# A change to a kernel

A Trainium2 kernel in raw Bass. Each change is traced through the code before it is run; then its result is given, and at the end why.

## The inputs

From the reference program:

~~~python
D_MODEL = 1024
BATCH = 1
SEQ = 256
DEPTH = 2
CHUNK = 64
MEM_LEN = 256
POOL_GROUPS = 4
POOL_WINDOWS = (2, 4, 8, 16)
POOL_WIDTH = D_MODEL // 2
POOL_GC = POOL_WIDTH // POOL_GROUPS
N_HEADS = 8
HEAD_DIM = 64
ATTN_WIDTH = N_HEADS * HEAD_DIM
IDX_HEADS = 8
IDX_DIM = 64
TOPK_MAX = 256
Q_BLOCK = 128
ATTN_SCALE = HEAD_DIM ** -0.5
IDX_W_SCALE = (IDX_DIM ** -0.5) * (IDX_HEADS ** -0.5)
MEM_HEADS = 4
MEM_HEAD_DIM = 128
MEM_WIDTH = MEM_HEADS * MEM_HEAD_DIM
MEM_SCALE = MEM_HEAD_DIM ** -0.5
N_BRANCH = 3
REL_BUCKETS = 32
REL_MAX_DIST = 1024
EPS = 1e-6
NEG = -1e30
IN_SPLITS = (POOL_WIDTH, POOL_WIDTH,
             ATTN_WIDTH, ATTN_WIDTH, ATTN_WIDTH, ATTN_WIDTH,
             IDX_HEADS * IDX_DIM, IDX_DIM, IDX_HEADS,
             MEM_WIDTH, MEM_WIDTH,
             N_BRANCH * D_MODEL)
IN_COLS = sum(IN_SPLITS)
DEPTH_2 = 1
N_META = 16
META_PAD = (-N_META) % CHUNK
DN_HEADS = 8
DN_DK = 128
DN_DV = 128
DN_QK = DN_HEADS * DN_DK
DN_VW = DN_HEADS * DN_DV
def setup_inputs(seed=0):
    out = dict(first_inputs(seed))
    for name, value in second_inputs(seed + 1).items():
        if name != "x":
            out[name + "_2"] = value
    return out
def setup_inputs(seed=0):
    import zlib
    import numpy as np
    out = dict(_drawn_inputs(seed))
    spreads = {}
    factors = {'pool_scale': 4.281,
     'mem_norm_g': 8.0,
     'norm1_w_2': 2.824,
     'dn_norm_w_2': 37.203,
     'norm2_w_2': 13.901,
     'final_norm_w_2': 8.267}
    for name, (base, spread) in spreads.items():
        noise = np.random.default_rng([zlib.crc32(name.encode()), seed]).standard_normal(out[name].shape)
        drawn = base * np.exp(spread * noise) if base else spread * noise
        out[name] = __import__('jax').numpy.asarray(drawn.astype(out[name].dtype))
    for name, factor in factors.items():
        out[name] = (out[name] * factor).astype(out[name].dtype)
    return out
~~~

## The kernel

This version passes the check below. Parts that the changes do not touch are left out, as marked.

~~~python
import math
from contextlib import ExitStack
import numpy as np
import concourse.bass as bass
from concourse import mybir
from concourse.alu_op_type import AluOpType as ALU
ACT = mybir.ActivationFunctionType
AX = mybir.AxisListType.X
F32 = mybir.dt.float32
F32R = mybir.dt.float32r
BF16 = mybir.dt.bfloat16
P = 128
D = 1024
KT = D // P
S = 256
NM = 16
T = NM + S
LAYERS = 2
# ... lines 19 to 31 left out
SLOTS = 4
BLK = KT * P
AHEAD = 2
RAW_SLOTS = 8
MEM_GROUPS = 4
LAYER_GROUPS = 20
ACT_EVACS = 52
# ... lines 39 to 41 left out
G_CONV, G_SC = 73, 73 + 24 * 5
G_COLS = G_SC + 8 * 3
DN = 8
C = 64
STEPS = 5
TP = STEPS * C
PADS = TP - T
# ... lines 49 to 52 left out
G2 = MEM_GROUPS + LAYERS * LAYER_GROUPS
G_U, G_BR, G_WO, G_GU, G_DOWN = G2 + 6, G2 + 18, G2 + 22, G2 + 24, G2 + 35
E2 = LAYERS * ACT_EVACS
# ... lines 56 to 60 left out
DN_SCALE = P ** -0.5
UNITS = 8
H_PITCH = 384
LAYER0_AT, LAYER1_AT, OUT_AT, GATE_UP_AT = 112, 112, 112, 112
PRE = 3
# ... lines 66 to 71 stand in the diff
            return scope.enter_context(nc.sbuf_tensor(name, shape, dt))
        def sem(name):
            return ctx.enter_context(nc.semaphore(name))
        stream_ps = [ctx.enter_context(nc.psum_tensor(f"stream_ps{s}", [P, 512], F32)) for s in range(SLOTS)]
        free_all = ctx.enter_context(nc.psum_tensor("free_ps", [P, 4, 512], F32))
        free_ps = [free_all[:, i, :] for i in range(4)]
        xT = sb("xT", [P, KT, T])
        with ExitStack() as first_h:
            h_hi, h_lo = (sb(n, [P, KT, T], F32R, first_h) for n in ("h_hi", "h_lo"))
            wide = sb("wide", [P, KT, T], scope=first_h)
# ... lines 82 to 88 stand in the diff
        w_lo_all = sb("w_lo", [P, SLOTS, KT, P], F32R)
        w_hi, w_lo = ([w[:, s, :, :] for s in range(SLOTS)] for w in (w_hi_all, w_lo_all))
        cst = sb("cst", [P, 2 * P])
        ident, ones = cst[:, 0:P], cst[:, P:2 * P]
        gains = sb("gains", [P, G_COLS])
        rstd = sb("rstd", [P, T])
# ... lines 95 to 146 left out
        with ExitStack() as two:
# ... lines 148 to 150 left out
            wide2 = sb("wide2", [P, KT, T], scope=two)
            cx = sb("cx", [P, KT, T + 2], scope=two)
            bcv = sb("bcv", [P, S], scope=two)
            rstd_x = sb("rstd_x", [P, T], scope=two)
            gate_out = sb("gate_out", [P, S], scope=two)
            with ExitStack() as dn:
                qkvT = sb("qkvT", [P, 3, DN, TP], scope=dn)
                decay = sb("decay", [P, STEPS * DN, C], scope=dn)
                with ExitStack() as conv:
                    st_raw = sb("st_raw", [P, RAW_SLOTS, T + 4], scope=conv)
                    var_x, mean_h = (sb(n, [P, T], scope=conv) for n in ("var_x", "mean_h"))
                    k_sq = sb("k_sq", [P, DN, T], scope=conv)
                    wba = sb("wba", [P, KT, 4 * DN], scope=conv)
# ... lines 164 to 170 stand in the diff
                lvl = sb("lvl", [P, 4, DN, C], scope=dn)
                n1 = sb("n1", [P, 2, 4, C // 2], scope=dn)
                xy = sb("xy", [P, 2, 2, 4, C], scope=dn)
                vb = sb("vb", [P, DN, P], scope=dn)
                kT_rows = sb("kT_rows", [P, DN, P], scope=dn)
                state = sb("state", [P, 2, DN, P], scope=dn)
                with ExitStack() as early:
                    x_hi, x_lo = (sb(n, [P, KT, T], F32R, early) for n in ("x_hi", "x_lo"))
                kqs = sb("kqs", [P, DN, 6, C], scope=dn)
                sc = sb("sc", [P, 6 * DN], scope=dn)
                at = sb("at", [P, 2, DN, C], scope=dn)
# ... lines 182 to 190 left out
        sz = xT[:, :, 0:S]
# ... lines 192 to 195 left out
        tri, tri_swap, after, rows_f, rows_b, same = (mat(i) for i in range(6))
# ... lines 197 to 201 left out
        hi_ready, lo_ready, blk_done, act_evac, dve_evac = (
            sem(n) for n in ("hi_ready", "lo_ready", "blk_done", "act_evac", "dve_evac"))
# ... lines 204 to 221 left out
        grow_out, grow_in, e_ready, decay_ready = (sem(n) for n in ("grow_out", "grow_in", "e_ready", "decay_ready"))
        zeros_ready, conv_done, l2sq_ready, l2_done, l2_used, l2rs_ready, l2_ready, x_out, x_back = (
            sem(n) for n in ("zeros_ready", "conv_done", "l2sq_ready", "l2_done", "l2_used", "l2rs_ready", "l2_ready", "x_out", "x_back"))
        dn_staged, dnv_staged, kkq_done, kkq_used, l_ready, lvl_ready, at_ready, vk_done, vk_used, vT_used, vdec_ready, ks_done, r_ready = (
            sem(n) for n in ("dn_staged", "dnv_staged", "kkq_done", "kkq_used", "l_ready", "lvl_ready", "at_ready", "vk_done", "vk_used", "vT_used", "vdec_ready",
# ... lines 227 to 237 left out
        held = sem("held")
# ... lines 239 to 250 left out
        def split_hi(act, G, s):
            act.wait_ge(w_in[s], 16 * (G + 1))
            act.wait_ge(blk_done, 4 * G + s + 1)
            nc.scalar.activation(w_hi[s][:, :, :], raw[:, s, :].rearrange("p (k n) -> p k n", k=KT),
                                 ACT.Copy).then_inc(hi_ready, 1)
        def split_lo(dve, G, s):
            dve.wait_ge(hi_ready, 4 * G + s + 1)
            nc.vector.tensor_tensor(w_lo[s][:, :, :], raw[:, s, :].rearrange("p (k n) -> p k n", k=KT),
                                    w_hi[s][:, :, :].bitcast(F32), ALU.subtract).then_inc(lo_ready, 1)
        def ahead(split, eng, G, s):
            split(eng, G + (s + AHEAD) // SLOTS, (s + AHEAD) % SLOTS)
# ... lines 262 to 268 left out
        def block_cols(pe, G, s, free, free_at, r_hi, r_lo, parts=None, at=None):
# ... lines 270 to 280 left out
        def first_blocks(pe, G, free, free_at, r_hi, r_lo, parts, count=2):
# ... lines 282 to 315 left out
        def evac(act, G, s, dst, func=ACT.Copy, scale=1.0):
# ... lines 317 to 341 left out
        def add_squares(pool, sq, ready, at, sums, count=KT):
# ... lines 343 to 368 left out
        def _(sp):
            first = 8 * LAYERS
            order = list(range(first, first + 8)) + list(range(0, first)) + list(range(first + 8, 4 * a["groups"] + AHEAD))
            for n, at in enumerate(order):
# ... lines 373 to 376 left out
                sp.dma_start(raw[:, s, :], a["stream"][at]).then_inc(w_in[s], 16)
# ... lines 378 to 395 left out
        def _(pool):
# ... lines 397 to 402 left out
            pool.dma_start(hankel[:, :, :], bass.AP(rel_dram.tensor, 0, [[1, P], [512, HEADS], [1, S]])).then_inc(hankel_in, 16)
# ... lines 404 to 406 left out
            for l in range(0, LAYERS):
                E0 = SLOTS + ACT_EVACS * l
                def mask_heads(hp):
                    at = masked[:, hp % 2, :, :]
# ... lines 411 to 413 left out
                    nc.gpsimd.tensor_tensor(at[:, :, P:3 * P], heads, both(slice(P, 3 * P)), ALU.add).then_inc(masked_ready, 1)
# ... lines 415 to 419 left out
                pool.wait_ge(act_evac, E0 + 24)
                src, dst = pu, sum_a
                for i in range(POOLG):
# ... lines 423 to 428 left out
                    src, dst = dst, (sum_b if dst is sum_a else sum_a)
# ... lines 430 to 442 left out
                for s in range(SLOTS):
                    pool.wait_ge(dve_evac, SLOTS + DVE_EVACS * l + 12 + s + 1)
                    mg = merged[:, 2 * s:2 * s + 2, :]
                    nc.gpsimd.tensor_tensor(mg, mg, soft[:, s % 2, :].rearrange("p (k n) -> p k n", k=2),
                                            ALU.add).then_inc(part_used, 1)
                if l == LAYERS - 1:
                    pool.wait_ge(mlo_ready, 4 * LAYERS)
                    nc.gpsimd.memset(rstd_x[:, 0:NM], 1.0)
                    nc.gpsimd.memset(var_x[:, 0:NM], 1.0)
                add_squares(pool, wideS, sq_ready, KT * (l + 1), sqsum_ready)
            pool.wait_ge(mlo_ready, 4 * LAYERS)
            for zeros in (st_raw[:, :, 0:2], st_raw[:, :, T + 2:], h32p[:, :, 0:PADS], qkvT[:, :, :, 0:PADS], cx[:, :, 0:1], cx[:, :, T + 1:]):
                op = nc.gpsimd.memset(zeros, 0.0)
            op.then_inc(zeros_ready, 1)
            grow_dram = a["gate_spill"].tensor
            pool.wait_ge(gsum_ready, 1)
# ... lines 459 to 467 stand in the diff
            for d in range(2):
                nc.gpsimd.tensor_copy(at[:, d, :, :], eye_c.unsqueeze(1).broadcast_to([P, DN, C]))
            pool.wait_ge(scal_ready, 1)
            nc.gpsimd.tensor_tensor(m_mask(META_LEVELS - 1), decay[:, (STEPS - 1) * DN:, m_tok],
                                    scal[:, STEPS - 1, 0:DN].unsqueeze(2).broadcast_to([P, DN, META]), ALU.mult)
            for level in range(META_LEVELS):
                if level in (0, META_LEVELS - 1):
                    nc.gpsimd.drain()
                op = nc.gpsimd.tensor_tensor(m_mask(level), m_mask(META_LEVELS - 1),
                                             col(5 + level)[:, m_tok].unsqueeze(1).broadcast_to([P, DN, META]), ALU.mult)
            op.then_inc(mask_decay_ready, 1)
            pool.wait_ge(l2_ready, 2)
            for t in range(0, GATE_STEPS):
                nc.gpsimd.drain()
                pool.wait_ge(r_ready, 2 * t + 1)
# ... lines 483 to 485 left out
                pool.wait_ge(vdec_ready, 2 * t + 1)
                pool.sem_inc(held, 1)
                nc.gpsimd.tensor_copy(sc[:, :], scal[:, bass.ds(t, 1), :].rearrange("p a n -> p (a n)")).then_inc(dn_staged, 1)
                for level in range(LEVELS):
                    if level == LEVELS - 1:
                        nc.gpsimd.drain()
                    for half in range(2):
# ... lines 493 to 497 left out
                        nc.gpsimd.tensor_tensor(lvl[:, lvl_slot(level), hs, :], lvl[:, 0, hs, :],
                                                col(5 + level).unsqueeze(1).broadcast_to([P, 4, C]), ALU.mult).then_inc(lvl_ready, 1)
# ... lines 500 to 526 left out
        def _(act):
            act.sem_inc(act_evac, SLOTS)
            act.dma_start(gains[:, :], a["gains"]).then_inc(gains_in, 16)
# ... lines 530 to 545 left out
            def split_mem_hi(l):
                for k in range(KT):
                    nc.scalar.activation(mem_hi[l][:, k, :], mem_raw[:, k, :], ACT.Copy, scale=gain_col(G_MEM, l)(k)).then_inc(memhi_ready, 1)
# ... lines 549 to 602 left out
            for l in range(0, LAYERS):
# ... lines 604 to 677 left out
                for br in range(0, 3):
                    for s in range(SLOTS):
                        ahead(split_hi, act, G + 15 + br, s)
                        if br == 2:
                            act.wait_ge(merged_ready, 4 * l + s + 1)
                            ks = slice(2 * s, 2 * s + 2)
                            nc.scalar.activation(hS_hi[l][:, ks, :], merged[:, ks, :], ACT.Copy, scale=0.5).then_inc(mhi_ready, 1)
                for n in range(KT):
# ... lines 686 to 689 left out
                    else:
                        if n == 0:
                            nc.scalar.activation(x_hi[:, :, 0:NM], h32t[:, :, 0:NM], ACT.Copy)
                        nc.scalar.activation(x_hi[:, n, NM:], xS[:, n, :], ACT.Copy, scale=both_gain[:, n:n + 1]).then_inc(uhi_ready, 1)
                    act.wait_ge(mlo_ready, 4 * l + 4)
                    nc.scalar.activation(wideS[:, n, :], xS[:, n, :], ACT.Square).then_inc(sq_ready, 1)
                    if l == LAYERS - 1:
                        if n == 0:
                            nc.scalar.activation(k_sq[:, :, 0:NM], xT[:, :, 0:NM], ACT.Square)
                        nc.scalar.activation(k_sq[:, n, NM:], xS[:, n, :], ACT.Square, scale=gain_col(G_FINAL)(n)).then_inc(xg_ready, 1)
# ... lines 700 to 710 left out
            nc.scalar.activation(var_x[:, NM:], var_x[:, NM:], ACT.Exp, scale=-1.0).then_inc(token_ready, 1)
# ... lines 712 to 714 left out
            nc.scalar.activation(mean_h[:, :], mean_h[:, :], ACT.Exp, scale=-0.5).then_inc(token_ready, 1)
# ... lines 716 to 721 left out
            def normalised_channels():
                for n in range(KT):
# ... lines 724 to 726 left out
                    nc.scalar.activation(qkvT[:, 0, n, PADS:], st_raw[:, n, 2:T + 2], ACT.Copy,
                                         scale=gains[:, G_CONV + 5 * n + 2:G_CONV + 5 * n + 3]).then_inc(act_evac, 1)
                    if n in (2, 3):
                        norm1_hi(n - 2)
                    if n == 4:
                        act.wait_ge(wba_in, 32)
                        nc.scalar.activation(ea[:, :], adt[:, 0:DN], ACT.Exp)
                    if n == 5:
# ... lines 735 to 751 stand in the diff
                return nc.scalar.activation(qkv, qkv, ACT.Silu)
            def l2_squares(i, half):
                if half == 0:
# ... lines 755 to 775 stand in the diff
            def factors():
                act.wait_ge(ba_done, 2)
                ba = free_ps[2][:, 0:STEPS * 2 * DN].rearrange("p (t n) -> p t n", t=STEPS)
                nc.scalar.activation(beta_t[:, :, :], ba[:, :, 0:DN], ACT.Tanh, scale=0.5).then_inc(th_ewu_ready, 1)
            def softplus():
                nc.scalar.preload_act_table_set(LOG_EXP)
                act.wait_ge(u_g_ready, 1)
                nc.scalar.activation(sp[:, :, :], sp[:, :, :], ACT.Exp)
                nc.scalar.drain()
                nc.scalar.activation(sp[:, :, :], sp[:, :, :], ACT.Ln, bias=ones[:, 0:1]).then_inc(th_ewu_ready, 1)
            def decay_sums():
                act.wait_ge(ba_done, 3)
                nc.scalar.activation(gcol[:, :], free_ps[2][:, 0:STEPS * DN], ACT.Copy)
                nc.scalar.activation(grow[:, :], free_ps[3][0:STEPS * DN, 0:P], ACT.Copy)
                nc.scalar.activation(exg[:, :, :, :], free_ps[2][:, 0:5 * STEPS * DN].rearrange("p (i t h) -> p i t h", i=5, t=STEPS),
# ... lines 791 to 805 stand in the diff
                act.wait_ge(blk_done, SLOTS + 4 * G + s + 1)
                act.sem_inc(held, 1)
                nc.scalar.activation(gate_out[:, :], stream_ps[s % 2][:, 0:S], ACT.Tanh, scale=0.5).then_inc(act_evac, 1)
# ... lines 809 to 832 stand in the diff
            def meta_n1(level):
                act.wait_ge(meta_done, M_N1(level))
# ... lines 835 to 846 stand in the diff
            meta_n1(3)
            meta_unit(3)
            act.wait_ge(meta_done, M_STATE)
            nc.scalar.activation(state[:, 0, :, :], free_all[:, 0:2, :].rearrange("p b (h n) -> p (b h) n", h=4), ACT.Copy).then_inc(s_ready, 2)
            act.sem_inc(gate_stored, 16)
            def step(t):
                def fill(block):
                    j, evacs = PRE + t, E2 + 24 + 2 * PRE + 6 * t
                    G = G_U + PRE + 2 * t
# ... lines 856 to 860 left out
                act.sem_inc(held, 1)
                nc.scalar.activation(vs[:, :, 0, :], qkvT[:, 2, :, bass.ds(C * (t + 1), C)], ACT.Copy)
                nc.scalar.activation(vs[:, :, 1, :], qkvT[:, 2, :, bass.ds(C * (STEPS - 1) - C * t, C)], ACT.Copy).then_inc(dnv_staged, 1)
# ... lines 864 to 892 left out
            nc.scalar.activation(ys_hi[:, halves[0], :], cx[:, halves[0], NM + 1:T + 1], ACT.Copy).then_inc(yshi_ready, 1)
# ... lines 894 to 900 left out
            nc.scalar.activation(ys_hi[:, halves[1], :], cx[:, halves[1], NM + 1:T + 1], ACT.Copy).then_inc(yshi_ready, 1)
# ... lines 902 to 914 left out
            nc.scalar.activation(wideD, wideD, ACT.Exp, scale=-0.5).then_inc(ors_ready, 1)
# ... lines 916 to 922 left out
            def sum_hi(q):
                act.wait_ge(dve_evac, SLOTS + D2 + 24 + 2 * q + 2)
                ks = slice(2 * q, 2 * q + 2)
                nc.scalar.activation(hW_hi[:, ks, :], wideD[:, ks, :], ACT.Copy, scale=0.5).then_inc(mhi_ready, 1)
# ... lines 927 to 933 left out
            def squares(G, D_at):
                for w in range(0, 2):
                    for s in range(SLOTS):
# ... lines 937 to 939 left out
                        nc.scalar.activation(ys_hi[:, n, :], xS[:, n, :], ACT.Copy, scale=gain_col(G_NORM2)(n)).then_inc(vhi_ready, 1)
# ... lines 941 to 1000 left out
        def _(dve):
# ... lines 1002 to 1071 left out
            for l in range(0, LAYERS):
# ... lines 1073 to 1197 left out
                for br in range(0, 3):
                    for s in range(SLOTS):
# ... lines 1200 to 1204 left out
                        part = soft[:, s % 2, :].rearrange("p (k n) -> p k n", k=2)
# ... lines 1206 to 1211 left out
                        nc.vector.scalar_tensor_tensor(out=merged[:, ks, :] if br == 0 else part,
                                                       in0=gates[:, 8 * br + 2 * s:8 * br + 2 * s + 2, :], scalar=1.0,
                                                       in1=stream_ps[s][:, :].rearrange("p (k n) -> p k n", k=2),
                                                       op0=ALU.add, op1=ALU.mult).then_inc(dve_evac, 1)
                        if br == 2:
                            nc.vector.drain()
                            nc.vector.tensor_tensor(merged[:, ks, :], merged[:, ks, :], part, ALU.add).then_inc(merged_ready, 1)
# ... lines 1219 to 1228 left out
                for n in range(KT):
                    dve.wait_ge(blk_done, SLOTS + 4 * (G + 18) + n + 1)
                    nc.vector.tensor_tensor(xS[:, n, :], stream_ps[n % SLOTS][:, 0:S], xS[:, n, :], ALU.add).then_inc(dve_evac, 1)
# ... lines 1232 to 1258 left out
            def next_lo(b):
                ahead(split_lo, dve, G2 + b // SLOTS, b % SLOTS)
            def normalised(n):
                dve.wait_ge(blk_done, SLOTS + 4 * G2 + n + 1)
                nc.vector.tensor_tensor(st_raw[:, n, 2:T + 2], stream_ps[n % SLOTS][:, 0:T], rstd[:, :], ALU.mult).then_inc(st_ready, 1)
            def norm1_lo(half):
                dve.wait_ge(nhi_ready, 2 * LAYERS + half + 1)
                ks = slice(4 * half, 4 * half + 4)
                nc.vector.tensor_tensor(hT_lo[:, ks, :], h32t[:, ks, :], hT_hi[:, ks, :].bitcast(F32), ALU.subtract).then_inc(nlo_ready, 1)
            def taps(pair):
                i, n = pair // 4, 2 * (pair % 4)
                dve.wait_ge(act_evac, SLOTS + E2 + 2 * pair + 2)
                for tap in (0, 1, 3, 4):
                    for m in (n, n + 1):
                        acc = qkvT[:, i, m, PADS:]
                        op = nc.vector.scalar_tensor_tensor(out=acc, in0=st_raw[:, m, tap:tap + T],
                                                            scalar=gains[:, G_CONV + 40 * i + 5 * m + tap:G_CONV + 40 * i + 5 * m + tap + 1],
                                                            in1=acc, op0=ALU.mult, op1=ALU.add)
                        if tap == 4:
                            op.then_inc(conv_done, 1)
                    if tap < 4:
                        nc.vector.drain()
            dve.wait_ge(zeros_ready, 1)
# ... lines 1282 to 1284 left out
            nc.vector.tensor_tensor(mean_h[:, :], free_ps[1][:, 0:T], var_x[:, :], ALU.mult).then_inc(mean_ready, 1)
# ... lines 1286 to 1294 left out
            for half in range(2):
# ... lines 1296 to 1299 left out
                nc.vector.tensor_tensor(h32t[:, ks, 0:NM], h32t[:, ks, 0:NM], rstd[:, 0:NM].unsqueeze(1).broadcast_to([P, 4, NM]),
                                        ALU.mult).then_inc(n32_ready, 1)
            next_lo(4)
            next_lo(5)
            normalised(4)
            normalised(5)
            norm1_lo(0)
            norm1_lo(1)
            next_lo(6)
# ... lines 1309 to 1327 stand in the diff
            dirs = ((0, f_rows), (1, b_rows))
            nc.vector.tensor_copy(factor(0), beta_t[:, :, :])
            for i, own, other in ((1, f_rows, b_rows), (2, b_rows, f_rows)):
                nc.vector.scalar_tensor_tensor(out=factor(i, own), in0=beta_t[own, :, :], scalar=-1.0, in1=exg[own, 0, :, :],
                                               op0=ALU.mult, op1=ALU.mult)
                nc.vector.tensor_copy(factor(i, other), exg[other, 1, :, :])
# ... lines 1334 to 1394 stand in the diff
            def meta_level(level):
                m = 1 << level
                dve.wait_ge(meta_done, M_Y(level))
                part = m_y.rearrange("p h (b i m) -> p (h b) i m", i=2, m=m)[:, :, 1, :]
                src = free_ps[1][m_rows, DN * META // 2:DN * META].rearrange("p (n m) -> p n m", m=m)
                nc.vector.tensor_tensor(part, part, src, ALU.subtract).then_inc(my_ready, 1)
# ... lines 1401 to 1413 left out
            nc.vector.tensor_tensor(m_x, eye_c[m_rows, m_tok].unsqueeze(1).broadcast_to([META, DN, META]), m_lvl(0), ALU.subtract).then_inc(mx_ready, 1)
            nc.vector.drain()
            nc.vector.transpose(m_y.rearrange("p h c -> p (h c)"), m_x.rearrange("p h c -> p (h c)")).then_inc(my_ready, 1)
            for level in range(1, META_LEVELS):
# ... lines 1418 to 1423 stand in the diff
            meta_unit(2)
            meta_level(3)
# ... lines 1426 to 1432 stand in the diff
                    if block < SLOTS:
                        unit(j, block, G, evacs, between)
                    else:
                        ahead(split_lo, dve, G + 1, block - SLOTS)
                for half in range(2):
                    hs = slice(4 * half, 4 * half + 4)
                    kkq = bank[half][1][:, :].rearrange("p (h i c) -> p h i c", h=4, i=2)
                    dec = lambda rows: decay[rows, bass.ds(DN * t + 4 * half, 4), :]
# ... lines 1441 to 1449 left out
                for half in range(2):
                    hs = slice(4 * half, 4 * half + 4)
                    dve.wait_ge(vk_done, 2 * t + half + 1)
                    nc.vector.tensor_tensor(vb[:, hs, :], bank[half][0][:, :].rearrange("p (h n) -> p h n", h=4),
                                            sc[:, 4 * half:4 * half + 4].unsqueeze(2).broadcast_to([P, 4, P]), ALU.mult).then_inc(vT_used, 1)
                fill(0)
                def right_side(half):
# ... lines 1457 to 1465 left out
                    op.then_inc(r_ready, 1)
                flat = lambda x: x.rearrange("p h c -> p (h c)")
                eye4 = eye_c.unsqueeze(1).broadcast_to([P, 4, C])
                for half in range(2):
                    dve.wait_ge(lvl_ready, 12 * t + half + 1)
                    nc.vector.tensor_tensor(xy[:, half, 1, :, :], eye4, lvl[:, lvl_slot(0), 4 * half:4 * half + 4, :], ALU.subtract).then_inc(x_part, 1)
# ... lines 1472 to 1475 left out
                for level in range(1, LEVELS):
                    m = 1 << level
                    for half in range(2):
                        dve.wait_ge(y_done, 10 * t + 2 * (level - 1) + half + 1)
                        for d, rows in dirs:
                            part = xy[rows, half, 0, :, :].rearrange("p h (b i m) -> p (h b) i m", i=2, m=m)[:, :, 1 - d, :]
# ... lines 1482 to 1490 left out
                if t < GATE_STEPS - 1:
                    for half in range(2):
# ... lines 1493 to 1495 left out
                        nc.vector.tensor_tensor(vb[:, hs, :], bank[half][0][:, :].rearrange("p (h n) -> p h n", h=4),
                                                sc[:, c:c + 4].unsqueeze(2).broadcast_to([P, 4, P]), ALU.mult).then_inc(vdec_ready, 1)
                fill(7)
                for half in range(2):
                    hs = slice(4 * half, 4 * half + 4)
                    dve.wait_ge(o_done, 2 * t + half + 1)
                    for d, at_tok in ((0, C * (t + 1)), (1, C * (STEPS - 1) - C * t)):
                        o = oT[:, hs, bass.ds(at_tok, C)]
                        part = bank[half][1][:, d * 4 * C:(d + 1) * 4 * C].rearrange("p (h c) -> p h c", h=4)
# ... lines 1505 to 1521 left out
            def branch_lo(half):
                ks = halves[half]
                dve.wait_ge(yshi_ready, half + 1)
                nc.vector.tensor_tensor(ys_lo[:, ks, :], cx[:, ks, NM + 1:T + 1], ys_hi[:, ks, :].bitcast(F32), ALU.subtract).then_inc(yslo_ready, 1)
# ... lines 1526 to 1555 left out
            for w in range(0, 2):
                for s in range(SLOTS):
# ... lines 1558 to 1561 left out
                    part, other, merge = (x[:, k, :].rearrange("p a n -> p (a n)") for x in (ga, gb, wideD))
# ... lines 1563 to 1587 left out
            def next_lo(b):
                ahead(split_lo, dve, G_GU + (b - AHEAD) // SLOTS, (b - AHEAD) % SLOTS)
# ... lines 1590 to 1649 left out
        def _(pe):
# ... lines 1651 to 1702 left out
            for l in range(0, LAYERS):
# ... lines 1704 to 1807 left out
                for br in range(0, 3):
                    pe.wait_ge(y_ready, 8 * l + (5, 6, 8)[br])
                    for s in range(SLOTS):
                        pe.wait_ge(hi_ready, 4 * (G + 15 + br) + s + 1)
                        if br == 0:
                            pe.wait_ge(act_evac, SLOTS + E + 48 + s + 1)
# ... lines 1814 to 1823 left out
                        mm.then_inc(blk_done, 1)
# ... lines 1825 to 1832 left out
            def qkv(first, last):
                for b in range(first, last):
                    if b < SLOTS:
                        free = (dve_evac, D2 + b + 1)
                    elif b < KT + SLOTS:
                        free = (st_ready, b - SLOTS + 1)
                    else:
                        free = (act_evac, E2 + b + 1)
                    if b < KT:
                        block_cols(pe, G2 + b // SLOTS, b % SLOTS, *free, x_hi, x_lo)
                    else:
                        block_cols(pe, G2 + b // SLOTS, b % SLOTS, *free, hT_hi, hT_lo, (nlo_ready, 2 * LAYERS + 1) if b == KT else None)
# ... lines 1845 to 1851 left out
            pe.wait_ge(zeros_ready, 1)
# ... lines 1853 to 1867 left out
            for i, m in enumerate((tri, tri_swap, after, rows_f, rows_b)):
                nc.tensor.matmul(free_ps[2][:, i * STEPS * DN:(i + 1) * STEPS * DN], m,
                                 log_decay[:, :, :].rearrange("p t h -> p (t h)"), start=True, stop=True)
            nc.tensor.matmul(free_ps[3][0:STEPS * DN, 0:P], log_decay[:, :, :].rearrange("p t h -> p (t h)"), tri,
                             start=True, stop=True).then_inc(ba_done, 1)
            def l2_sums(n):
                pe.wait_ge(l2sq_ready, n + 1)
                if n:
                    pe.wait_ge(l2_used, n)
# ... lines 1877 to 1888 stand in the diff
                    if s in (0, 1, 2):
                        pe.wait_ge(act_evac, SLOTS + evacs + s - 1)
                    if s in (0, 3):
                        pe.wait_ge(dve_evac, SLOTS + D2 + 2 * j + s // 3)
                block_part(s, ks, *((hT_hi, hT_lo) if s < 2 else (hB_hi, hB_lo)))
            def gate(j, s, G, evacs, ks):
                if ks[0] == 0:
                    pe.wait_ge(lo_ready, 4 * G + s + 1 + SLOTS)
                    if s:
                        pe.wait_ge(act_evac, SLOTS + evacs + s + 1)
                    else:
                        pe.wait_ge(dve_evac, SLOTS + D2 + 2 * j + 2)
                block_part(s, ks, hB_hi, hB_lo)
            def block_part(s, ks, hi, lo):
                for k in ks:
                    mm = mm3(stream_ps[s % 2][:, 0:hi.shape[-1]], w_hi[s][:, k, :], w_lo[s][:, k, :], hi[:, k, :], lo[:, k, :],
# ... lines 1905 to 1925 stand in the diff
                nc.tensor.transpose(free_ps[2 + h // 4][0:C, cols], qkvT[:, 2, h, 0:C], ident)
                mm = nc.tensor.transpose(stream_ps[2 + h // 4][0:C, cols], qkvT[:, 1, h, 0:C], ident)
            mm.then_inc(meta_done, 1)
            meta_filler(4, 5, 6)
# ... lines 1930 to 1958 left out
            pe.sem_inc(su_done, 2)
            pe.sem_inc(vnew_done, 1)
            def step(t):
                def filler(place):
                    for n in FILL.get(place, ()):
                        block, ks = n // 4, range(n % 4 * 2, n % 4 * 2 + 2)
                        j, G, evacs = PRE + t, G_U + PRE + 2 * t, E2 + 24 + 2 * PRE + 6 * t
# ... lines 1966 to 2003 left out
                for level in range(LEVELS):
# ... lines 2005 to 2007 left out
                    for half in range(2 if level else 0):
# ... lines 2009 to 2012 left out
                        pe.sem_inc(held, 1)
# ... lines 2014 to 2021 left out
                    for half in range(2 if level else 0):
                        pe.wait_ge(n1_ready, 10 * t + 2 * (level - 1) + half + 1)
                        pe.wait_ge(x_part, 10 * t + 2 * (level - 1) + half + 1)
                        pe.sem_inc(held, 1)
# ... lines 2026 to 2185 left out
def kernel(**inputs):
# ... lines 2187 to 2193 left out
    gains = [channels(i["norm_g"].reshape(-1)), channels(i["mem_norm_g"].reshape(-1)), channels(i["pool_scale"].reshape(-1)),
# ... lines 2195 to 2200 left out
    tokens = np.concatenate([i["meta_tokens_2"], i["x"][0]], 0)
# ... lines 2202 to 2219 left out
    a["gate_spill"] = nc.dram_tensor("gate_spill", (P, 2 * KT, T), F32, kind="Internal").ap()
# ... lines 2221 to 2225 left out
~~~

## The check

Each version is built for the chip and then run in the instruction-level simulator with its race detector on. The run must end, and the outputs must be finite and agree with the reference within bounds. A version can fail by a data race, a semaphore race, a deadlock, NaN or inf, wrong values, a read of memory that it has not written, or a refusal by the build. The simulator fills memory that was never written with NaN and refuses most reads of bytes that still belong to an earlier tile.

## Change 1, to the kernel above

~~~diff
--- before.py
+++ after.py
@@ -66,6 +66,7 @@
 GATE_STEPS = STEPS - 1
 META = 32
 META_LEVELS = 4
+META_DECAY = (STEPS - 1) * DN
 def build(nc, a, out):
     with ExitStack() as ctx:
         def sb(name, shape, dt=F32, scope=ctx):
@@ -82,7 +83,8 @@
         sb("h_before", [P, 96])
         h_tiles = sb("h_tiles", [P, 2 * KT, H_PITCH], F32R)
         scal = sb("scal", [P, STEPS, 6 * DN])
-        sb("h_behind", [P, 3 * KT * T - 96 - 2 * KT * H_PITCH - STEPS * 6 * DN])
+        gcol = sb("gcol", [P, STEPS * DN])
+        sb("h_behind", [P, 3 * KT * T - 96 - 2 * KT * H_PITCH - STEPS * 7 * DN])
         hT_hi, hT_lo = (h_tiles[:, i * KT:(i + 1) * KT, 0:T] for i in range(2))
         raw = sb("raw", [P, SLOTS, BLK])
         w_hi_all = sb("w_hi", [P, SLOTS, KT, P], F32R)
@@ -164,7 +166,6 @@
                     baT = sb("baT", [4 * DN, TP], scope=conv)
                     adt = sb("adt", [P, 2 * DN], scope=conv)
                     beta_t, dt_u, sp, log_decay = (sb(n, [P, STEPS, DN], scope=conv) for n in ("beta_t", "dt_u", "sp", "log_decay"))
-                    gcol = sb("gcol", [P, STEPS * DN], scope=conv)
                     grow = sb("grow", [STEPS * DN, P], scope=conv)
                     exg = sb("exg", [P, 5, STEPS, DN], scope=conv)
                     ea = sb("ea", [P, DN], scope=conv)
@@ -459,9 +460,13 @@
             for d in range(2):
                 pool.dma_start(bass.AP(grow_dram, d * STEPS * DN * C, [[C, STEPS * DN], [1, C]]), grow[:, d * C:(d + 1) * C]).then_inc(grow_out, 16)
             pool.wait_ge(grow_out, 32)
-            for d in range(2):
-                pool.dma_start(decay[d * C:(d + 1) * C, :, :].rearrange("p n c -> p (n c)"),
-                               bass.AP(grow_dram, d * STEPS * DN * C, [[0, C], [1, STEPS * DN * C]])).then_inc(grow_in, 16)
+            def spread_decay(first, last):
+                for d in range(2):
+                    pool.dma_start(decay[d * C:(d + 1) * C, first:last, :].rearrange("p n c -> p (n c)"),
+                                   bass.AP(grow_dram, (d * STEPS * DN + first) * C, [[0, C], [1, (last - first) * C]])).then_inc(grow_in, 16)
+            spread_decay(META_DECAY, STEPS * DN)
+            pool.wait_ge(l2_done, 3)
+            spread_decay(0, META_DECAY)
             pool.wait_ge(decay_ready, 1)
             nc.gpsimd.memset(state[:, 1, :, :], 0.0)
             pool.wait_ge(c2_in, 16)
@@ -735,17 +740,15 @@
                         ba_columns()
                     if n == 6:
                         factors()
-            def qkv_channels(i, between={}):
-                for n in range(KT):
-                    ahead(split_hi, act, G2 + 2 * i + n // SLOTS, n % SLOTS)
-                    s = n % SLOTS
-                    act.wait_ge(blk_done, SLOTS + 4 * G2 + 8 * i + n + 1)
-                    act.wait_ge(conv_done, 8 * i + n - RAW_SLOTS + 1)
-                    nc.scalar.activation(st_raw[:, n, 2:T + 2], stream_ps[s][:, 0:T], ACT.Copy)
-                    nc.scalar.activation(qkvT[:, bass.ds(i, 1), n, PADS:].rearrange("p a n -> p (a n)"), stream_ps[s][:, 0:T], ACT.Copy,
-                                         scale=gains[:, bass.ds(G_CONV + 40 * i + 5 * n + 2, 1)]).then_inc(act_evac, 1)
-                    if n in between:
-                        between[n]()
+            def hi(b):
+                split_hi(act, G2 + b // SLOTS, b % SLOTS)
+            def channel(b):
+                i, n, s = b // KT, b % KT, b % SLOTS
+                act.wait_ge(blk_done, SLOTS + 4 * G2 + b + 1)
+                act.wait_ge(conv_done, b - RAW_SLOTS + 1)
+                nc.scalar.activation(st_raw[:, n, 2:T + 2], stream_ps[s][:, 0:T], ACT.Copy)
+                nc.scalar.activation(qkvT[:, i, n, PADS:], stream_ps[s][:, 0:T], ACT.Copy,
+                                     scale=gains[:, G_CONV + 5 * b + 2:G_CONV + 5 * b + 3]).then_inc(act_evac, 1)
             def silu(i):
                 act.wait_ge(conv_done, 8 * i + 8)
                 qkv = qkvT[:, i, :, PADS:]
@@ -755,21 +758,25 @@
                     nc.scalar.drain()
                 hs = slice(4 * half, 4 * half + 4)
                 nc.scalar.activation((wide2, k_sq)[i][:, hs, :], qkvT[:, i, hs, PADS:], ACT.Square).then_inc(l2sq_ready, 1)
-            def decay_exp():
-                act.wait_ge(e_ready, 1)
-                nc.scalar.activation(decay[:, :, :], decay[:, :, :], ACT.Abs)
+            def decay_part(part):
+                return decay[:, (META_DECAY, 0)[part]:(STEPS * DN, META_DECAY)[part], :]
+            def decay_abs(part):
+                act.wait_ge(e_ready, part + 1)
+                nc.scalar.activation(decay_part(part), decay_part(part), ACT.Abs)
+            def decay_exp(part):
                 nc.scalar.drain()
-                nc.scalar.activation(decay[:, :, :], decay[:, :, :], ACT.Exp, scale=-1.0).then_inc(decay_ready, 1)
-            def silu_squares(i):
-                silu(i)
-                l2_squares(i, 0)
+                nc.scalar.activation(decay_part(part), decay_part(part), ACT.Exp, scale=-1.0).then_inc(decay_ready, 1)
             def l2_log(n):
-                if n < 2:
+                if n % 2 == 0:
                     nc.scalar.preload_act_table_set(LOG_EXP)
                 act.wait_ge(l2_done, n + 1)
                 for h in range(4):
                     op = nc.scalar.activation((wide2, k_sq)[n // 2][:, 4 * (n % 2) + h, :], free_ps[h][:, 0:T], ACT.Ln, bias=eps_col[:, 0:1])
                 op.then_inc(l2_used, 1)
+            def l2_exp(i):
+                nc.scalar.drain()
+                sq = (wide2, k_sq)[i]
+                nc.scalar.activation(sq[:, :, :], sq[:, :, :], ACT.Exp, scale=-0.5).then_inc(l2rs_ready, 1)
             def ba_columns():
                 act.wait_ge(ba_done, 1)
                 nc.scalar.activation(baT[:, :], free_ps[1][0:4 * DN, 0:TP], ACT.Copy).then_inc(baT_ready, 1)
@@ -791,15 +798,15 @@
                                      ACT.Exp).then_inc(gsum_ready, 1)
             normalised_channels()
             act.wait_ge(zeros_ready, 1)
-            qkv_channels(1, {1: softplus, 4: decay_sums, 7: lambda: silu_squares(0)})
-            qkv_channels(2, {0: lambda: l2_squares(0, 1), 4: lambda: l2_log(0), 5: decay_exp})
             def unit(j, s, G, evacs):
                 ahead(split_hi, act, G, s)
                 if s in (0, 3):
-                    dst = (cx[:, bass.ds(j, 1), 1:T + 1] if s == 0 else sz[:, bass.ds(j, 1), :]).rearrange("p a n -> p (a n)")
-                    act.wait_ge(blk_done, SLOTS + 4 * G + s + 1)
-                    act.sem_inc(held, 1)
-                    nc.scalar.activation(dst, stream_ps[s % 2][:, 0:T if s == 0 else S], ACT.Copy if s == 0 else ACT.Silu).then_inc(act_evac, 1)
+                    unit_out(j, s, G)
+            def unit_out(j, s, G):
+                dst = (cx[:, bass.ds(j, 1), 1:T + 1] if s == 0 else sz[:, bass.ds(j, 1), :]).rearrange("p a n -> p (a n)")
+                act.wait_ge(blk_done, SLOTS + 4 * G + s + 1)
+                act.sem_inc(held, 1)
+                nc.scalar.activation(dst, stream_ps[s % 2][:, 0:T if s == 0 else S], ACT.Copy if s == 0 else ACT.Silu).then_inc(act_evac, 1)
             def gate(n, s, G, evacs):
                 ahead(split_hi, act, G, s)
                 act.wait_ge(gate_stored, 16 * (n + 1))
@@ -809,24 +816,68 @@
                 act.wait_ge(act_evac, SLOTS + evacs + 3 + s)
                 act.sem_inc(held, 1)
                 act.dma_start(a["gate_spill"][:, bass.ds(n, 1), 0:S].rearrange("p a n -> p (a n)"), gate_out[:, :]).then_inc(gate_stored, 16)
-            act.wait_ge(zeros_ready, 1)
+            hi(10)
+            channel(8)
+            hi(11)
+            softplus()
+            channel(9)
+            hi(12)
+            channel(10)
+            hi(13)
+            channel(11)
+            hi(14)
+            channel(12)
+            hi(15)
+            decay_sums()
+            channel(13)
+            hi(16)
+            channel(14)
+            hi(17)
+            silu(0)
+            hi(18)
+            channel(15)
+            l2_squares(0, 0)
+            hi(19)
+            channel(16)
+            hi(20)
+            l2_squares(0, 1)
+            channel(17)
+            hi(21)
+            l2_log(0)
+            channel(18)
+            hi(22)
+            channel(19)
+            hi(23)
+            l2_log(1)
+            hi(24)
+            channel(20)
+            l2_exp(0)
+            channel(21)
+            hi(25)
+            silu(1)
+            hi(26)
+            channel(22)
+            l2_squares(1, 0)
+            channel(23)
+            l2_squares(1, 1)
+            unit_out(0, 0, G_U)
+            l2_log(2)
+            hi(27)
+            hi(28)
+            l2_log(3)
+            l2_exp(1)
+            hi(29)
+            hi(30)
+            decay_abs(0)
+            decay_exp(0)
             act.wait_ge(x_out, 16)
-            silu(1)
-            unit(0, 0, G_U, E2 + 24)
-            l2_squares(1, 0)
-            l2_squares(1, 1)
-            l2_log(1)
-            unit(0, 1, G_U, E2 + 24)
-            l2_log(2)
-            unit(0, 2, G_U, E2 + 24)
-            l2_log(3)
-            nc.scalar.drain()
-            for sq in (k_sq, wide2):
-                nc.scalar.activation(sq[:, :, :], sq[:, :, :], ACT.Exp, scale=-0.5).then_inc(l2rs_ready, 1)
-            unit(0, 3, G_U, E2 + 24)
+            unit_out(0, 3, G_U)
+            unit_out(1, 0, G_U + 1)
+            hi(31)
+            hi(32)
             silu(2).then_inc(v_ready, 1)
-            for m in range(4, 4 * (PRE - 1)):
-                unit(m // 4, m % 4, G_U + m // 4, E2 + 24 + 2 * (m // 4))
+            hi(33)
+            unit_out(1, 3, G_U + 1)
             act.sem_inc(vk_used, 1)
             def meta_unit(s):
                 unit(PRE - 1, s, G_U + PRE - 1, E2 + 24 + 2 * (PRE - 1))
@@ -835,12 +886,14 @@
                 nc.scalar.activation(m_n1, free_ps[1][m_rows, 0:DN * META // 2].rearrange("p (h c) -> p h c", h=DN),
                                      ACT.Copy).then_inc(mn1_ready, 1)
             meta_unit(0)
+            decay_abs(1)
             act.wait_ge(meta_done, M_ROWS)
             for half in range(2):
                 op = nc.scalar.activation(kT_rows[m_rows, 4 * half:4 * half + 4, :],
                                           stream_ps[2 + half][m_rows, :].rearrange("p (h n) -> p h n", h=4), ACT.Copy)
             op.then_inc(mkT_ready, 1)
             meta_n1(1)
+            decay_exp(1)
             meta_unit(1)
             meta_n1(2)
             meta_unit(2)
@@ -1309,19 +1362,27 @@
             next_lo(7)
             normalised(6)
             normalised(7)
+            def lo(b):
+                split_lo(dve, G2 + b // SLOTS, b % SLOTS)
             taps(0)
             factors_first()
+            lo(10)
+            lo(11)
             taps(1)
-            next_lo(8)
-            next_lo(9)
             factors_last()
+            lo(12)
+            lo(13)
             taps(2)
-            next_lo(10)
-            next_lo(11)
+            lo(14)
+            lo(15)
             taps(3)
-            next_lo(12)
-            next_lo(13)
+            lo(16)
+            lo(17)
             taps(4)
+            lo(18)
+            lo(19)
+            taps(5)
+            lo(20)
             dve.wait_ge(gsum_ready, 1)
             factor = lambda i, rows=slice(0, P): scal[rows, :, i * DN:(i + 1) * DN]
             f_rows, b_rows = slice(0, C), slice(C, P)
@@ -1334,61 +1395,75 @@
             for i in range(3):
                 op = nc.vector.tensor_copy(factor(3 + i), exg[:, 2 + i, :, :])
             op.then_inc(scal_ready, 1)
-            next_lo(14)
-            next_lo(15)
-            taps(5)
-            next_lo(16)
-            next_lo(17)
+            def decay_exponents(part, first, last):
+                dve.wait_ge(grow_in, 32 * (part + 1))
+                nc.vector.tensor_tensor(decay[:, first:last, :], decay[:, first:last, :],
+                                        gcol[:, first:last].unsqueeze(2).broadcast_to([P, last - first, C]), ALU.subtract).then_inc(e_ready, 1)
+            def l2_scale(i):
+                x = qkvT[:, i, :, PADS:]
+                dve.wait_ge(l2rs_ready, i + 1)
+                nc.vector.scalar_tensor_tensor(out=x, in0=x, scalar=DN_SCALE if i == 0 else 1.0, in1=(wide2, k_sq)[i][:, :, :],
+                                               op0=ALU.mult, op1=ALU.mult).then_inc(l2_ready, 1)
+            row = lambda j, at, n: cx[:, bass.ds(j, 1), at:at + n].rearrange("p a n -> p (a n)")
+            tokens = lambda j, at: row(j, NM + at, S)
+            acc = bcv[:, :]
+            def gated_in(j, G, evacs):
+                dve.wait_ge(act_evac, SLOTS + evacs + 1)
+                dve.wait_ge(blk_done, SLOTS + 4 * G + 2)
+                nc.vector.tensor_tensor(row(j, 1, T), stream_ps[1][:, 0:T], row(j, 1, T), ALU.mult).then_inc(dve_evac, 1)
+            def gated_conv(j):
+                nc.vector.drain()
+                nc.vector.tensor_scalar(acc, tokens(j, 0), gains[:, bass.ds(G_SC + 3 * j, 1)], None, ALU.mult)
+                for tap in (1, 2):
+                    nc.vector.drain()
+                    nc.vector.scalar_tensor_tensor(out=acc, in0=tokens(j, tap), scalar=gains[:, bass.ds(G_SC + 3 * j + tap, 1)], in1=acc,
+                                                   op0=ALU.mult, op1=ALU.add)
+            def gated_out(j, G):
+                nc.vector.drain()
+                dve.wait_ge(blk_done, SLOTS + 4 * G + 3)
+                nc.vector.tensor_tensor(tokens(j, 1), stream_ps[0][:, 0:S], acc, ALU.mult).then_inc(dve_evac, 1)
             taps(6)
-            next_lo(18)
-            next_lo(19)
-            dve.wait_ge(grow_in, 32)
-            nc.vector.tensor_tensor(decay[:, :, :], decay[:, :, :], gcol[:, :].unsqueeze(2).broadcast_to([P, STEPS * DN, C]),
-                                    ALU.subtract).then_inc(e_ready, 1)
+            lo(21)
+            lo(22)
+            decay_exponents(0, META_DECAY, STEPS * DN)
             taps(7)
-            next_lo(20)
-            next_lo(21)
+            lo(23)
+            lo(24)
             taps(8)
-            next_lo(22)
-            next_lo(23)
+            lo(25)
+            lo(26)
             taps(9)
+            gated_in(0, G_U, E2 + 24)
+            gated_conv(0)
+            lo(27)
+            gated_out(0, G_U)
+            lo(28)
+            l2_scale(1)
+            lo(29)
+            lo(30)
+            taps(10)
+            gated_in(1, G_U + 1, E2 + 26)
+            gated_conv(1)
+            lo(31)
+            gated_out(1, G_U + 1)
+            lo(32)
+            taps(11)
+            lo(33)
+            decay_exponents(1, 0, META_DECAY)
+            dve.sem_inc(r_ready, 1)
+            dve.sem_inc(vdec_ready, 1)
             def unit(j, s, G, evacs, between=None):
-                row = lambda at, n: cx[:, bass.ds(j, 1), at:at + n].rearrange("p a n -> p (a n)")
-                x = lambda at: row(NM + at, S)
-                acc = bcv[:, :]
                 if s == 1:
                     ahead(split_lo, dve, G, s)
-                    dve.wait_ge(act_evac, SLOTS + evacs + 1)
-                    dve.wait_ge(blk_done, SLOTS + 4 * G + s + 1)
-                    nc.vector.tensor_tensor(row(1, T), stream_ps[s % 2][:, 0:T], row(1, T), ALU.mult).then_inc(dve_evac, 1)
+                    gated_in(j, G, evacs)
                     if between:
                         between()
-                    nc.vector.drain()
-                    nc.vector.tensor_scalar(acc, x(0), gains[:, bass.ds(G_SC + 3 * j, 1)], None, ALU.mult)
-                    for tap in (1, 2):
-                        nc.vector.drain()
-                        nc.vector.scalar_tensor_tensor(out=acc, in0=x(tap), scalar=gains[:, bass.ds(G_SC + 3 * j + tap, 1)], in1=acc,
-                                                       op0=ALU.mult, op1=ALU.add)
+                    gated_conv(j)
                 elif s == 2:
-                    nc.vector.drain()
-                    dve.wait_ge(blk_done, SLOTS + 4 * G + s + 1)
-                    nc.vector.tensor_tensor(x(1), stream_ps[s % 2][:, 0:S], acc, ALU.mult).then_inc(dve_evac, 1)
+                    gated_out(j, G)
                     ahead(split_lo, dve, G, s)
                 else:
                     ahead(split_lo, dve, G, s)
-            for n in range(4):
-                unit(0, n, G_U, E2 + 24)
-                if n in (1, 3):
-                    taps(10 + n // 2)
-            for i, inv in ((1, k_sq), (0, wide2)):
-                x = qkvT[:, i, :, PADS:]
-                dve.wait_ge(l2rs_ready, 2 - i)
-                nc.vector.scalar_tensor_tensor(out=x, in0=x, scalar=DN_SCALE if i == 0 else 1.0, in1=inv[:, :, :],
-                                               op0=ALU.mult, op1=ALU.mult).then_inc(l2_ready, 1)
-            dve.sem_inc(r_ready, 1)
-            dve.sem_inc(vdec_ready, 1)
-            for m in range(4, 4 * (PRE - 1)):
-                unit(m // 4, m % 4, G_U + m // 4, E2 + 24 + 2 * (m // 4))
             dve.sem_inc(o_used, 2)
             def meta_unit(s):
                 unit(PRE - 1, s, G_U + PRE - 1, E2 + 24 + 2 * (PRE - 1))
@@ -1418,6 +1493,7 @@
                 masked_kk(level).then_inc(ml_ready, 1)
             dve.wait_ge(meta_done, M_ROWS)
             nc.vector.tensor_tensor(vb[m_rows, :, :], values, spread(0), ALU.mult).then_inc(mv_ready, 1)
+            l2_scale(0)
             meta_level(1)
             meta_unit(1)
             meta_level(2)
@@ -1426,7 +1502,7 @@
             meta_unit(3)
             dve.wait_ge(meta_done, M_NEW)
             nc.vector.tensor_tensor(vb[m_rows, :, :], values, spread(3), ALU.mult).then_inc(mv_ready, 1)
-            dve.wait_ge(decay_ready, 1)
+            dve.wait_ge(decay_ready, 2)
             def step(t):
                 def fill(block, between=None):
                     j, G, evacs = PRE + t, G_U + PRE + 2 * t, E2 + 24 + 2 * PRE + 6 * t
@@ -1877,12 +1953,12 @@
                 for j in range(4):
                     mm = nc.tensor.matmul(free_ps[j][:, 0:T], ones, (wide2, k_sq)[n // 2][:, 4 * (n % 2) + j, :], start=True, stop=True)
                 mm.then_inc(l2_done, 1)
-            qkv(13, 20)
+            qkv(13, 19)
             pe.wait_ge(gsum_ready, 1)
             l2_sums(0)
-            qkv(20, 23)
+            qkv(19, 21)
             l2_sums(1)
-            qkv(23, 24)
+            qkv(21, 24)
             def unit(j, s, G, evacs, ks=range(KT)):
                 if ks[0] == 0:
                     pe.wait_ge(lo_ready, 4 * G + s + 1 + SLOTS)
@@ -1905,21 +1981,23 @@
                              k == 0, k == KT - 1)
                 if ks[-1] == KT - 1:
                     mm.then_inc(blk_done, 1)
-            pe.wait_ge(act_evac, SLOTS + E2 + 24)
-            for m in range(0, 4 * (PRE - 1)):
-                if m in (2, 3):
-                    l2_sums(m)
+            unit(0, 0, G_U, E2 + 22)
+            l2_sums(2)
+            unit(0, 1, G_U, E2 + 24)
+            l2_sums(3)
+            for m in range(2, 4 * (PRE - 1) - 1):
                 unit(m // 4, m % 4, G_U + m // 4, E2 + 24 + 2 * (m // 4))
-            def meta_filler(*pieces):
-                for n in pieces:
-                    unit(PRE - 1, n // 4, G_U + PRE - 1, E2 + 24 + 2 * (PRE - 1), range(n % 4 * 2, n % 4 * 2 + 2))
-            meta_filler(0, 1, 2, 3)
             pe.wait_ge(l2_used, 4)
             pe.wait_ge(l2_ready, 1)
             for h in range(DN):
                 key = qkvT[:, 1, h, m_tok]
                 mm = nc.tensor.matmul(free_ps[0][m_rows, h * META:(h + 1) * META], key, key, start=True, stop=True)
             mm.then_inc(meta_done, 1)
+            unit(PRE - 2, 3, G_U + PRE - 2, E2 + 24 + 2 * (PRE - 2))
+            def meta_filler(*pieces):
+                for n in pieces:
+                    unit(PRE - 1, n // 4, G_U + PRE - 1, E2 + 24 + 2 * (PRE - 1), range(n % 4 * 2, n % 4 * 2 + 2))
+            meta_filler(0, 1, 2, 3)
             pe.wait_ge(v_ready, 1)
             for h in range(DN):
                 cols = slice(h % 4 * P, (h % 4 + 1) * P)
~~~

### Trace

1. The diff, hunk by hunk.
- `META_DECAY = (STEPS - 1) * DN` = 32.
- `gcol` moves from scope `conv` to just behind `scal`; `h_behind` shrinks by 40.
- Pool: the load of `decay` splits into rows 32:40 and 0:32, with `l2_done` between them; `grow_in`.
- ACT: `qkv_channels` becomes `hi`/`channel`, and `unit_out` is split out. `decay_abs`/`decay_exp` take a part, `l2_exp(i)` is per tensor, and the sequence is flat. `act_evac`, `l2rs_ready`, `decay_ready`.
- ACT meta: `decay_abs(1)` and `decay_exp(1)` are inserted.
- DVE: `lo(b)`, `decay_exponents(part)`, `l2_scale(i)`, `gated_in/conv/out`, a new order, and `decay_ready` 2 before the steps.
- PE: `qkv` cut at 19 and 21, `unit(0,0)` with evacs `E2 + 22`, `l2_sums(2)`/`(3)` around `unit(0,1)`, and the last unit after the key products.

2. Layout. `3*KT*T` = 6528; less 96, less 6144 leaves 288; less `STEPS*7*DN` = 280 leaves 8, so `h_behind` stays positive and the total is unchanged. `gcol` is words 6480 to 6520 of the region. The old `wide` covered 4352 to 6528, so `gcol` lies in its channel row 7. Could a reader of `wide` still be running? ACT writes `gcol` in `decay_sums`, after `act.wait_ge(zeros_ready, 1)`, and Pool raises that after `add_squares`. `h_tiles` ends at 6240, so hT is not touched. Inside `conv`, `grow`, `exg` and `ea` move down 40 words and now end at word 6016.

3. Overlays on `conv`. In words: `lvl` 0-2048, `n1` to 2304, `xy` to 3328, `vb` to 4352, `kT_rows` to 5376, `state` to 7424. `k_sq` is 2752-4928 (`st_raw` 2208 plus two of 272). Pool's `memset(state[:, 1, :, :])` starts at 6400, past `conv`. `kT_rows` and `vb` reuse `k_sq`; its last reader is `l2_scale(1)`. PE waits `l2_ready` 1 before the key products, and ACT writes `kT_rows` only after `meta_done` M_ROWS, so it is ordered. `vb` is written by DVE itself, later, after its own wait for `meta_done` M_ROWS, which PE raises behind its wait for `l2_ready` 1. `st_raw` is last read by `taps(11)`, before every meta write on DVE.

4. `grow_in`. DVE waits 32 for part 0 and 64 for part 1, on one semaphore. The Trainium skill's DMA page warns that two transfers in flight on one semaphore can satisfy the earlier wait. Can part 1's DMAs start before DVE passes 32? Pool first does `pool.wait_ge(l2_done, 3)`. That needs `l2sq_ready` 3, from `l2_squares(1, 0)` behind `silu(1)`, which waits `conv_done` 16. Those increments end in `taps(7)`, which stands after `decay_exponents(0, ...)` on DVE. So 32 has been passed before any further increment.

5. The pieces of `decay`. Source offset `(d*40 + first)*64` with length `(last-first)*64`: part 0 is 512 elements from row 32, part 1 is 2048 from row 0. Meta reads `decay[:, (STEPS - 1) * DN:, m_tok]`, rows 32 to 39, after `decay_ready` 1. The steps read `DN*t` for t = 0..3, rows 0 to 31, after `decay_ready` 2. ACT waits `e_ready` 1 and 2, and each Abs is followed by a drain inside `decay_exp`. While Pool reads part 0, DVE and ACT touch only part 1.

6. Weight splits. Old `next_lo(7)` is block 9. The new calls are `lo(10)` to `lo(33)`, each once in order, and `hi(10)` to `hi(33)` likewise. `meta_unit(0)` goes on with 34, as block 32+2.

7. Trips, early. DVE `lo(11)` needs `hi(11)`, behind `channel(8)`: block 8 uses `lo(8)`, `conv_done` 1 from `taps(0)`, already issued. `softplus` needs `factors_first`, before `lo(10)`. `lo(13)` needs `hi(13)` behind `channel(10)`: `conv_done` 3, `taps(1)`. `decay_sums` needs `ba_done` 3, which follows `factors_last`, before `lo(12)`.

8. Trips, middle. `lo(17)` needs `hi(17)` behind `channel(14)`: `conv_done` 7, `taps(3)`, done. `lo(20)` needs `hi(20)` behind `channel(16)`: `conv_done` 9, `taps(4)`, done. PE runs `l2_sums(0)` after block 18, and `lo(18)` needs `hi(18)` after `silu(0)`, `conv_done` 8, done. `l2_log(1)` needs `l2_done` 2, after block 20 with `lo(20)`. `channel(20)` needs `conv_done` 13, `taps(6)`, which needs channels 12 and 13. `silu(1)` needs `taps(7)`, which needs channels 14 and 15 and `grow_in` 32. No cycle.

9. Trips, late. `channel(23)` precedes `unit_out(0,0)`. PE `unit(0,0)` needs `lo(24)`, before `taps(8)`. `lo(26)` needs `hi(26)` behind `silu(1)`. `gated_in(0)` needs `unit_out(0,0)` and block 25. `lo(27)` and `lo(28)` need `hi(27)` and `hi(28)`: `l2_done` 3, block 23, block 24. `l2_scale(1)` needs `l2_exp(1)`, which needs `l2_done` 4, after `unit(0,1)`. `lo(30)` needs `hi(30)`, after block 26. `gated_in(1)` needs `unit_out(1,0)` and block 29; `lo(31)` and `lo(32)` need blocks 27 and 28. `silu(2)` needs `taps(11)`; then `hi(33)` frees `lo(33)`. PE's `unit(1,3)` follows the key products, which need `l2_used` 4 and `l2_ready` 1. ACT's `decay_abs(1)` needs `decay_exponents(1)`, with Pool's second load freed by `l2_done` 3. No cycle.

10. PSUM banks and `act_evac`. `unit(0,0)` with `E2 + 22` waits `SLOTS + E2 + 21`: channel 20, the last reader of bank 0. `unit(0,1)` waits 24, all channels, so bank 1 and also stream banks 2 and 3 are free for the meta transposes. `unit(0,2)` waits 25, which is `unit_out(0,0)`. `unit(0,3)` waits `dve_evac` `D2 + 1`, and `unit(1,0)` waits `act_evac` 25 and `dve_evac` 2. `unit(1,3)` waits 3. ACT's increments keep the old order: (0,0), (0,3), (1,0), (1,3). Key products write `free_ps[0]` after `l2_used` 4.

11. `l2_scale` order. `l2_scale(1)` waits `l2rs_ready` 2 and increments first; `l2_scale(0)` waits 1 and makes `l2_ready` 2. PE wants the key at 1; Pool wants both at 2 before staging steps. `l2_exp(0)` and `l2_exp(1)` each begin with a drain after the logs. Does meta alias `wide2`, now alive longer? The view definitions at lines 182 to 201 are left out; the printed meta lines name no such alias. ACT's step 0 staging follows M_STATE, after DVE's second `mv_ready`, which is after `l2_scale(0)`.

12. The wait `x_out` now stands after `unit_out(0,0)`. That evacuation writes `cx`, while `sz` is the view of `xT`. `unit_out(0,3)`, the first write of `sz`, still follows `act.wait_ge(x_out, 16)`. The source of that DMA is left out; its name and `sz` point to `xT`.

13. Operands and tables. `gated_conv` keeps its drains, and `gated_out` drains before reading `acc`. `l2_log` preloads at n = 0 and 2; between n = 0 and n = 1 only Copy runs. The Exp of `decay_exp(1)` follows Silu; the Trainium skill's ScalarE page says that a back-end pass places a load before each activation needing one.

14. Weighing. No fault was found. The riskiest new access is the second load of `decay` on the shared `grow_in`, closed by `pool.wait_ge(l2_done, 3)`, which reaches back through `taps(7)` to the earlier wait. What remains are the unseen views of `wide2` and the unseen source of `x_out`. The forecast is a pass.

Verdict before the run: it passes the check (chance of passing: 84 in 100).

### Result

The version passed the check. It also gave the right result on a Trainium2 chip.

## Why change 1 passed

A near version failed with a data race:

~~~text
RaceCondition: Single-core race (core 0)
READ(gcol) without proper synchronization with prior op WRITE(state) which is Pool instruction #117, but this READ is only synchronized with Pool instructions through #105.
Prior Instruction I-964 :  PL TensorTensor out=[dt.float32@state_set+256:[[2048, 128], [1, 256]]] in=[dt.float32@state_set+768:[[2048, 128], [1, 256]], dt.float32@cst2_set+1184:[[1600, 128], [0, 8], [1, 32]]] op=AluOpType.mult 
[cut]
~~~

From that version to this one:

~~~diff
--- before.py
+++ after.py
@@ -84,5 +84,6 @@
         h_tiles = sb("h_tiles", [P, 2 * KT, H_PITCH], F32R)
         scal = sb("scal", [P, STEPS, 6 * DN])
-        sb("h_behind", [P, 3 * KT * T - 96 - 2 * KT * H_PITCH - STEPS * 6 * DN])
+        gcol = sb("gcol", [P, STEPS * DN])
+        sb("h_behind", [P, 3 * KT * T - 96 - 2 * KT * H_PITCH - STEPS * 7 * DN])
         hT_hi, hT_lo = (h_tiles[:, i * KT:(i + 1) * KT, 0:T] for i in range(2))
         raw = sb("raw", [P, SLOTS, BLK])
@@ -166,5 +167,4 @@
                     adt = sb("adt", [P, 2 * DN], scope=conv)
                     beta_t, dt_u, sp, log_decay = (sb(n, [P, STEPS, DN], scope=conv) for n in ("beta_t", "dt_u", "sp", "log_decay"))
-                    gcol = sb("gcol", [P, STEPS * DN], scope=conv)
                     grow = sb("grow", [STEPS * DN, P], scope=conv)
                     exg = sb("exg", [P, 5, STEPS, DN], scope=conv)
~~~

The easiest break was the late read of `gcol`. Splitting the decay work leaves `decay_exponents(1, 0, META_DECAY)` near the end of DVE's sequence before the meta part, while Pool passes `pool.wait_ge(decay_ready, 1)` after part 0 alone and goes on to the `m_mask` products.

The near version kept `gcol` in `conv`. Counted from the start of that scope, it fills words 5680 to 5720, and `state` starts at 5376. The message's write, `state_set+256` with 256 elements, covers 5632 to 5888, so it overwrites `gcol`. The message names the pair: a READ of `gcol` against Pool instruction #117, with the reader synchronized only through #105. The second subtraction is the likely read, since the first precedes `decay_ready` 1.

In the kernel before the change, one subtraction read all of `gcol` before the single `decay_ready` increment, so Pool's wait protected it. Here `gcol` stands right behind `scal`, outside `conv`, and `h_behind` gives up its 40 words per partition; the view definitions are left out, but the passing run found no race on those words.

The deciding rule is code and message: a buffer that outlives its scope's reuse needs its own bytes or an ordering. The near version on a chip was not run.

The trace in hindsight. Step 2 came closest, placing `gcol` at words 6480 to 6520, but checked only readers of the old `wide`, not why it left `conv`. Step 3 closed Pool's `state` overlay with "starts at 6400, past `conv`"; that is true of the memset, yet the mask write at 5632 to 5888, shown by the message, went unexamined. Step 14 therefore ranked `grow_in` riskiest and passed over the real hazard. Steps 2, 7, 11 and 12 rest partly on left-out lines (views, factor helpers, meta ordering, the `x_out` source). The pass settles for this run the doubts about `wide2` and `x_out`.

To carry over. When an operation is split and its second part runs later, recheck every operand it reads against scoped buffers that reuse those bytes, and recheck what each old completion count, such as `decay_ready` 1, still protects.
